# A change to a kernel

A Trainium2 kernel in Tile. Each change is traced through the code before it is run; then its result is given, and at the end why.

## The inputs

From the reference program:

~~~python
D_MODEL = 1024
BATCH = 1
SEQ = 256
DEPTH = 2
BRANCH_WIDTH = 512
N_BRANCHES = 3
SWA_Q_HEADS = 8
SWA_KV_HEADS = 2
SWA_GROUP = SWA_Q_HEADS // SWA_KV_HEADS
SWA_HEAD_DIM = BRANCH_WIDTH // SWA_Q_HEADS
WINDOW = 128
N_BUCKETS = 32
MAX_DISTANCE = 128
CONV_CHANNELS = BRANCH_WIDTH
CONV_WIDTH = 31
MLA_HEADS = 8
MLA_Q_RANK = 256
MLA_KV_RANK = 128
MLA_NOPE_DIM = 64
MLA_ROPE_DIM = 32
MLA_V_DIM = BRANCH_WIDTH // MLA_HEADS
ROPE_THETA = 10000.0
Q_BLOCK = 128
D_FF = 4 * D_MODEL
EPS = 1e-6
NEG_INF = -1e30
IN_SPLIT_SIZES = (
    SWA_Q_HEADS * SWA_HEAD_DIM,
    SWA_KV_HEADS * SWA_HEAD_DIM,
    SWA_KV_HEADS * SWA_HEAD_DIM,
    2 * CONV_CHANNELS,
    MLA_Q_RANK,
    MLA_KV_RANK,
    MLA_ROPE_DIM,
    N_BRANCHES * D_MODEL,
)
IN_COLS = sum(IN_SPLIT_SIZES)
IN_SPLIT_POINTS = tuple(sum(IN_SPLIT_SIZES[: i + 1]) for i in range(len(IN_SPLIT_SIZES) - 1))
GRID_W = 64
CTX_LEN = 256
RET_HEADS = 4
RET_DK = 128
RET_DV = 128
RET_CHUNK = 128
NA_HEADS = 8
def setup_inputs(seed=0):
    out = dict(first_inputs(seed))
    for name, value in second_inputs(seed + 1).items():
        if name != "x":
            out[name + "_2"] = value
    return out
def setup_inputs(seed=0):
    import zlib
    import numpy as np
    out = dict(_drawn_inputs(seed))
    spreads = {}
    factors = {'swa_sinks': 7.705,
     'g_q_norm': 8.0,
     'g_kv_norm': 4.817,
     'b_dw': 2.871,
     'b_conv_ln': 5.753,
     'ctx_2': 3.421,
     'b_mod_2': 5.042,
     'ab_log_decay_2': 28.64,
     'ab_rpb_2': 64.0,
     'pool_scale_2': 5.812,
     'moe_b_r1_2': 40.706,
     'moe_b_r2_2': 46.406}
    for name, (base, spread) in spreads.items():
        noise = np.random.default_rng([zlib.crc32(name.encode()), seed]).standard_normal(out[name].shape)
        drawn = base * np.exp(spread * noise) if base else spread * noise
        out[name] = jnp.asarray(drawn.astype(out[name].dtype))
    for name, factor in factors.items():
        out[name] = (out[name] * factor).astype(out[name].dtype)
    return out
~~~

## The kernel

This version passes the check below. Parts that the changes do not touch are left out, as marked.

~~~python
import math
from contextlib import ExitStack
import numpy as np
import concourse.bass as bass
import concourse.tile as tile
from concourse import mybir
F32 = mybir.dt.float32
F32R = mybir.dt.float32r
BF16 = mybir.dt.bfloat16
U32 = mybir.dt.uint32
I32 = mybir.dt.int32
AF = mybir.ActivationFunctionType
# ... lines 13 to 20 left out
def _rope_cols():
    half = 16
    freqs = np.exp(np.float32(-math.log(10000.0)) * np.arange(half, dtype=np.float32) / np.float32(half))
# ... lines 24 to 52 left out
def pack(items):
    off, parts, o = {}, [], 0
    for n, a in items:
# ... lines 56 to 58 left out
        parts.append(a.astype(np.float32) if a.dtype != np.float32 else a)
# ... lines 60 to 113 left out
def pool_bands():
    s = np.arange(256)[:, None]
    bands = []
    for w in (2, 4, 8, 16):
        lo, hi, r = pool_counts(w)
        m = np.where((s >= lo) & (s < hi), r, 0.0) - (s == np.arange(256))
        bands.append(np.stack([m[:128, :136], m[128:, 120:]]))
# ... lines 121 to 227 left out
class K:
# ... lines 229 to 234 left out
    def pool(self, st, name, bufs=1, **kw):
# ... lines 236 to 254 left out
        nc.tensor.matmul(ps, wh, xh, start=start, stop=False, skip_group_check=True)
        nc.tensor.matmul(ps, wh, xl, start=False, stop=False, skip_group_check=True)
        nc.tensor.matmul(ps, wl, xh, start=False, stop=stop, skip_group_check=True)
    def mmt(self):
        return self.pmm.tile([128, 2, 256], F32, name="mm")
# ... lines 260 to 323 left out
    def s256(self, name, bufs=1):
# ... lines 325 to 352 left out
    def a4(self, name, tag, bufs, shape=(128, 4, 256), dt=F32):
# ... lines 354 to 385 left out
    def t5_bias(self):
# ... lines 387 to 415 left out
        for i in range(3):
# ... lines 417 to 423 left out
            parts.append(bd.rearrange("p g h -> p (g h)"))
# ... lines 425 to 460 left out
        ps = self.smt()
# ... lines 462 to 496 left out
        ps = self.smt()
# ... lines 498 to 509 left out
        ps = self.proj([t["wcq"][l]], xg, blocks=2, width=256, kh=8)[0]
# ... lines 511 to 513 left out
        for b, ps in enumerate(banks):
# ... lines 515 to 575 left out
        live = set(range(len(gens)))
# ... lines 577 to 584 left out
    def attend(self, qk, nkeys, scale, bias, sink, pv):
# ... lines 586 to 589 left out
        for g in range(2):
# ... lines 591 to 615 left out
            for kt in range(nkeys // 128):
# ... lines 617 to 621 left out
                sbs.append(sb)
# ... lines 623 to 625 left out
    def swa(self, l, qT, kT, vr):
        nc, P = self.nc, self.P
        yh, yl = self.ytile("yah"), self.ytile("yal")
        sink = P("sink")[:, l * 8:l * 8 + 8]
        for blk in range(2):
# ... lines 631 to 643 left out
            self.split_to(yps.rearrange("p (a b) -> p a b", a=4), hi=yh[:, :, sl], lo=yl[:, :, sl])
            yield
        return yh, yl
# ... lines 647 to 655 left out
        ps = self.smt()
# ... lines 657 to 693 left out
    def mla(self, l):
        nc, C = self.nc, self.C
        qf, kf, vr = self.qf, self.kf, self.vr
        yh, yl = self.ytile("ych"), self.ytile("ycl")
        for blk in range(2):
# ... lines 699 to 711 left out
            self.split_to(yps, hi=yh[:, :, sl], lo=yl[:, :, sl])
            yield
        return yh, yl
# ... lines 715 to 729 left out
    def conv_tail(self, l, acc):
        nc, P = self.nc, self.P
        ps = self.smt()
# ... lines 733 to 739 left out
        ps = self.smt()
# ... lines 741 to 752 left out
        yh, yl = self.ytile("ybh"), self.ytile("ybl")
        self.split_to(acc, 0.5, hi=yh, lo=yl)
        return yh, yl
    def mlp(self, l):
# ... lines 757 to 770 left out
        def down(g, h):
            for half in range(2):
                src = t["wdn"][l, g * 512:(g + 1) * 512, :].rearrange("(p j) c -> p j c", j=4)[:, 2 * half:2 * half + 2, :]
                wh, wl = self.load_w(src.rearrange("p j c -> p (j c)"))
                for jj in range(2):
                    j = half * 2 + jj
# ... lines 777 to 781 left out
        ps = self.mmt()
# ... lines 783 to 902 left out
        for b, ps in enumerate(self.rows_proj(src(0), x)):
            nc.vector.tensor_copy(kc[:, b, :], ps)
        for b, ps in enumerate(self.rows_proj(src(1), x)):
# ... lines 906 to 925 left out
        for b, ps in enumerate(self.proj(src(2), x)):
            nc.vector.tensor_copy(self.nkc[:, 2 * b:2 * b + 2, :], ps)
        self.nvc = self.pbn.tile([128, 2, 512], F32, name="nvc")
        for b, ps in enumerate(self.rows_proj(src(3), x)):
# ... lines 930 to 933 left out
        for b, ps in enumerate(banks):
# ... lines 935 to 950 left out
        for b, ps in enumerate(self.proj(src(6), x)):
            nc.vector.tensor_copy(nqT[:, 2 * b:2 * b + 2, :], ps)
        nkT = self.n4("nkT")
        for b, ps in enumerate(self.proj(src(2), x)):
            nc.vector.tensor_copy(nkT[:, 2 * b:2 * b + 2, :], ps)
        nv = self.n4("nv", (128, 2, 512))
        for b, ps in enumerate(self.rows_proj(src(3), x)):
# ... lines 958 to 1010 left out
        ps = self.smt()
# ... lines 1012 to 1016 left out
        ps = self.smt()
# ... lines 1018 to 1020 left out
        ps = self.smt()
# ... lines 1022 to 1056 left out
    def state(self, i, j, mu, r, ps, order=(0, 1, 2, 3)):
# ... lines 1058 to 1076 left out
    def na(self, nqT, nkT, nv):
        nc = self.nc
        yt = lambda n: self.pby.tile([128, 4, 256], F32R, name=n, tag="nay")
        yh, yl = yt("nah"), yt("nal")
# ... lines 1081 to 1100 left out
        def back(u):
# ... lines 1102 to 1105 left out
            P = Ps.pop(u)
# ... lines 1107 to 1115 left out
            if h == 7:
                sl = slice(blk * 128, (blk + 1) * 128)
                self.split_to(yps[blk], hi=yh[:, :, sl], lo=yl[:, :, sl])
# ... lines 1119 to 1125 left out
        return yh, yl
    def retention(self, rq, rk, rv, rg):
# ... lines 1128 to 1142 left out
        def back(h):
            att, qd = parts.pop(h)
# ... lines 1145 to 1173 left out
        yh, yl = (self.pby.tile([128, 4, 256], F32R, name=n, tag="rty") for n in ("rth", "rtl"))
        for b in range(2):
# ... lines 1176 to 1179 left out
            self.split_to(ps, hi=yh[:, :, sl], lo=yl[:, :, sl])
        return yh, yl
# ... lines 1182 to 1194 left out
    def pool_mixer(self):
# ... lines 1196 to 1205 left out
        def window(g):
# ... lines 1207 to 1212 left out
            zs[g] = self.hdp.tile([128, 2, 256], F32, name="plz", tag="hT" if g % 2 else "hd")
# ... lines 1214 to 1232 left out
    def moe(self, l, halves=(0, 1)):
# ... lines 1234 to 1248 left out
        psl = self.smt()
        for b in range(2):
            nc.tensor.transpose(psl[:, b * 40:b * 40 + 40], lT[:, b * 128:(b + 1) * 128], self.ident[0:40, 0:40])
        rc, lgt, nr = self.rc[l], sm("lgt", 40), sm("nr", 40)
        for b in range(2):
            V.tensor_scalar(nr[:, b], rc[:, 0], nm[:, b:b + 1], None, op0=ALU.mult)
            V.tensor_add(nr[:, b], nr[:, b], rc[:, 1])
        for b in range(2):
            V.scalar_tensor_tensor(lgt[:, b], psl[:, b * 40:b * 40 + 40], r[:, b:b + 1], nr[:, b], op0=ALU.mult, op1=ALU.add)
        tr = self.trp.tile([128, 2, 1024], F32, name="tr")
        for c in halves:
            for b in range(2):
                nc.scalar.activation(tr[:, b].rearrange("p (k a) -> p k a", k=8)[:, :, c * 64:(c + 1) * 64],
                                     banks[b][c].rearrange("p (a k) -> p k a", k=8), AF.Identity, bias=nm[:, b:b + 1],
                                     scale=r[:, b:b + 1])
        def top(x, n, name):
            m8, i8, ix = sm(name + "m", 8), sm(name + "i", 8, U32), sm(name + "x", n)
            for b in range(2):
                V.max(m8[:, b], x[:, b])
                V.max_index(i8[:, b], m8[:, b], x[:, b])
            V.tensor_copy(ix, i8[:, :, 0:n])
            return m8, ix
        gm, gi = top(lgt[:, :, 0:8], 1, "g")
        off, le = sm("off", 4), sm("le", 32)
        for b in range(2):
            V.tensor_scalar(off[:, b], iota[:, 0:4], gi[:, b], -1.0e38, op0=ALU.not_equal, op1=ALU.mult)
        for b in range(2):
            V.tensor_tensor(le[:, b].rearrange("p (g e) -> p g e", g=4), lgt[:, b, 8:40].rearrange("p (g e) -> p g e", g=4),
                            off[:, b, :, None].to_broadcast([128, 4, 8]), op=ALU.add)
        em, ei = top(le, 2, "e")
        A, o2 = sm("selA", 32, BF16), sm("o2", 32)
        for b in range(2):
            V.tensor_scalar(o2[:, b], iota[:, 0:32], ei[:, b, 1:2], None, op0=ALU.is_equal)
        for b in range(2):
            V.scalar_tensor_tensor(A[:, b], iota[:, 0:32], ei[:, b, 0:1], o2[:, b], op0=ALU.is_equal, op1=ALU.add)
        ps = self.smt()
        nc.tensor.matmul(ps[:, 0:64], self.trib, A.rearrange("p b e -> p (b e)"), start=True, stop=False, skip_group_check=True)
        nc.tensor.matmul(ps[:, 32:64], self.oneb, A[:, 0], start=False, stop=True, skip_group_check=True)
        pos = sm("pos", 32)
        V.tensor_scalar(pos, A, -1.0, 1000.0, op0=ALU.add, op1=ALU.mult)
        V.tensor_add(pos, pos, ps[:, 0:64].rearrange("p (b e) -> p b e", b=2))
        dms = [None] * 16
        def dispatch(p):
            d = self.dmp.tile([128, 2, 2, 64], F32, name="Dm")
            V.tensor_tensor(d, CC("iota")[:, None, None, 0:64].to_broadcast([128, 2, 2, 64]),
                            pos[:, :, 2 * p:2 * p + 2, None].to_broadcast([128, 2, 2, 64]), op=ALU.is_equal)
            dms[p] = d.rearrange("p b e s -> p b (e s)")
        xsel, sct, wsl = [None] * 16, [None] * 16, [None] * 16
        def gather(p):
            dispatch(p)
            xsel[p] = self.xsp.tile([128, 8, 128], F32, name="xs")
        def gather_half(p, h):
            ps = self.pmod.tile([128, 4, 128], F32, name="mod") if h else self.mmt().rearrange("p a b -> p (a b)").rearrange(
                "p (k s) -> p k s", k=4)
            for k in range(4):
                kk = h * 4 + k
                for b in range(2):
                    nc.tensor.matmul(ps[:, k, :], tr[:, b, kk * 128:(kk + 1) * 128], dms[p][:, b], start=(b == 0),
                                     stop=(b == 1))
            ab = self.mod2[l]
            for k in range(4):
                kk = h * 4 + k
                if k % 2:
                    nc.scalar.activation(xsel[p][:, kk, :], ps[:, k, :], AF.Identity, bias=ab[:, 1, kk:kk + 1],
                                         scale=ab[:, 0, kk:kk + 1])
                else:
                    V.tensor_scalar(xsel[p][:, kk, :], ps[:, k, :], ab[:, 0, kk:kk + 1], ab[:, 1, kk:kk + 1], op0=ALU.mult,
                                    op1=ALU.add)
        def scatter(p):
            d = dms[p]
            ps = self.pmod.tile([128, 2, 256], F32, name="mod")
            for b in range(2):
                nc.tensor.transpose(ps[:, 0, b * 128:(b + 1) * 128], d[:, b], self.ident)
            for b in range(2):
                nc.tensor.matmul(ps[:, 1, 0:2], d[:, b], comb[:, b, 2 * p:2 * p + 2], start=(b == 0), stop=(b == 1),
                                 skip_group_check=True)
            s = self.scp.tile([128, 256], F32R, name="sct")
            w = self.scp.tile([128, 1], F32, name="wsl")
            V.tensor_copy(s, ps[:, 0, :])
            V.tensor_copy(w[0:64], ps[0:64, 1, 0:1])
# ... lines 1329 to 1334 stand in the diff
            for j in range(2):
                ps = flat(self.mmt())
                for k in range(8):
                    for e in range(2):
                        mm = nc.tensor.matmul(ps[e * 64:(e + 1) * 64, :], x[:, k, e * 64:(e + 1) * 64],
                                         wts[l, p][j][e][k // 4][:, (k % 4) * 512:(k % 4 + 1) * 512], start=(k == 0),
# ... lines 1341 to 1346 stand in the diff
            hd = self.hdp.tile([128, 512], F32, name="hd")
            nc.scalar.activation(th, g, AF.Tanh, scale=0.5)
            V.scalar_tensor_tensor(th, th, 1.0, g, op0=ALU.add, op1=ALU.mult)
            V.scalar_tensor_tensor(hd.rearrange("p (k a) -> p a k", k=4), th.rearrange("p (a k) -> p a k", k=4), 0.5,
                                   u.rearrange("p (a k) -> p a k", k=4), op0=ALU.mult, op1=ALU.mult)
            return hd
        gather(0)
        gather_half(0, 0)
        gather_half(0, 1)
        hd = gateup(0)
        ge, gs, w1, w2 = sm("ge", 4), sm("gs", 1), sm("w1", 1), sm("w2", 1)
        V.tensor_sub(ge, lgt[:, :, 0:4], bc(gm[:, :, 0:1], 4))
        nc.scalar.activation(ge, ge, AF.Exp)
        V.tensor_reduce(gs, ge, axis=AX.X, op=ALU.add)
        V.reciprocal(gs, gs)
        V.tensor_sub(w2, em[:, :, 1:2], em[:, :, 0:1])
        nc.scalar.activation(w2, w2, AF.Exp)
        V.tensor_scalar(w1, w2, 1.0, None, op0=ALU.add)
        V.reciprocal(w1, w1)
        V.tensor_mul(w1, w1, gs)
        V.tensor_mul(w2, w2, w1)
        comb = sm("comb", 32)
        for b in range(2):
            V.tensor_scalar(comb[:, b], iota[:, 0:32], ei[:, b, 0:1], w1[:, b], op0=ALU.is_equal, op1=ALU.mult)
        V.tensor_mul(o2, o2, bc(w2, 32))
        V.tensor_add(comb, comb, o2)
        scatter(0)
        self.state(l, 0, mu, r, self.pmod.tile([128, 2, 256], F32, name="mod"))
        ps = self.smt()
        nc.tensor.matmul(ps[:, 0:32], self.oneb, A[:, 0], start=True, stop=False)
        nc.tensor.matmul(ps[:, 0:32], self.oneb, A[:, 1], start=False, stop=True)
        ov = sm("ov", 32)
        V.scalar_tensor_tensor(ov, pos, 63.5, comb, op0=ALU.is_ge, op1=ALU.mult)
        cnt = self.sp.tile([128, 1], F32, name="cnt")
        V.tensor_reduce(cnt, ps[:, 0:32], axis=AX.X, op=ALU.max)
        cnti = self.sp.tile([128, 1], I32, name="cnti")
        V.tensor_copy(cnti, cnt)
        cnts = self.cnts = self.sp.tile([128, 32], I32, name="cnts")
        V.tensor_copy(cnts, ps[:, 0:32])
        acc = [self.smt() for _ in range(3)] + [self.pmd.tile([128, 512], F32, name="md")]
        acc = [a.rearrange("p (a b) -> p a b", a=2) for a in acc]
        def down(p, hd):
            ps = flat(self.mmt())
            for k in range(4):
                mm = nc.tensor.transpose(ps[:, k * 128:(k + 1) * 128], hd[:, k * 128:(k + 1) * 128], self.ident)
            hT = self.hdp.tile([128, 4, 128], F32, name="hT")
            nc.scalar.copy(hT.rearrange("p a b -> p (a b)"), ps)
            if p < 15:
                with tc.issue_after(mm.ins):
                    gather_half(p + 1, 1)
            for half in range(2):
                ps = flat(self.mmt())
                for k in range(4):
# ... lines 1400 to 1410 stand in the diff
                    o = acc[dd // 2][:, dd % 2, :]
                    nc.tensor.matmul(o, yh[:, cs], sct[p], start=(p == 0 and dd % 2 == 0), stop=False, skip_group_check=True)
                    nc.tensor.matmul(o, yl[:, cs], sct[p], start=False, stop=(p == 15), skip_group_check=True)
        for p in range(16):
            if p:
                hd = gateup(p)
            with tc.issue_after(self.after):
                if p:
                    scatter(p)
                if p < 15:
                    gather(p + 1)
                    gather_half(p + 1, 0)
            down(p, hd)
            if p != 5:
                self.load()
            if p == 2 and l == 0:
                self.pool_prep()
            if p == 5:
                rv = nc.values_load(cnti[0:1, 0:1], min_val=0, max_val=256)
                with tc.If(rv > 64):
                    self.overflow(l, ov, cnts, tr)
                self.load()
            if p == 14 and l == 1:
                self.gb = self.trp.tile([128, 2, 1024], F32, name="gb", tag="tr")
                nc.scalar.dma_start(self.gb, t["lnout"][None].broadcast_to([128, 2, 1024]))
        for k in range(8):
            V.scalar_tensor_tensor(self.xT[:, k, :], acc[k // 2][:, k % 2, :], m[:, 40 + k:41 + k], self.xT[:, k, :],
                                   op0=ALU.mult, op1=ALU.add)
    def load(self, n=1):
        t, nc = self.t, self.nc
        for _ in range(n):
            g = self.nload
            if g == 96:
                return
            self.nload += 1
            l, p, j = g // 48, g // 3 % 16, g % 3
            name, k = (("wg", 8), ("wu", 8), ("wdn2", 4))[j]
            if p > 1 and j == 0:
                self.rv = [nc.values_load(self.cnts[0:1, 2 * p + e:2 * p + e + 1], engines=[mybir.EngineType.SP], min_val=0,
                                          max_val=256) for e in range(2)]
            w = [[None, None], [None, None]]
            cols = j == 2 and p == 15
            for i, (e, h) in enumerate(((0, 0), (1, 0), (0, 1), (1, 1)) if cols else ((0, 0), (0, 1), (1, 0), (1, 1))):
                i += g % 4 * 4
                v = t[name][l, 2 * p + e].rearrange("(p k) c -> p k c", k=k)
                if len(self.mws) == i:
                    self.mws.append((self.mwp if i < 12 else self.mwq).tile([128, 2048], F32, name="mw", tag=f"mw{i}"))
                wt = w[e][h] = self.mws[i]
                v = v[:, :, h * 512:(h + 1) * 512] if cols else v[:, h * k // 2:(h + 1) * k // 2, :]
                nc.sync.dma_start(wt.rearrange("p (k c) -> p k c", k=4 if cols else k // 2), v,
                                  **(dict(cond=self.rv[e] > 0) if COND and p > 1 else {}))
            self.wts.setdefault((l, p), []).append(w)
    def open_mw(self):
        st = self.smw = ExitStack()
        self.mwp = self.pool(st, "mwp", 1, side="right")
        self.wts, self.mws, self.nload = {}, [], 0
    def open_c(self):
        st = self.sc = ExitStack()
        pc = self.pc = self.pool(st, "pc")
        self.CC = self.const(pc, consts_c(), "cc", "cC", self.nc.gpsimd)
        self.trib, self.oneb = (pc.tile([128, 128], BF16, name=n) for n in ("trib", "oneb"))
        self.nc.vector.tensor_copy(self.trib, self.CC("tri"))
        self.nc.vector.tensor_copy(self.oneb, self.ones)
        self.xsp = self.pool(st, "xsp", 2)
        self.trp = self.pool(st, "trp", 1)
        self.dmp = self.pool(st, "dmp", 3)
        self.scp = self.pool(st, "scp", 3)
        self.hdp = self.pool(st, "hdp", 1)
        self.yp = self.pool(st, "yp", 2)
        self.sp = self.pool(st, "sp3", 1)
        if NMW > 12:
            self.mwq = self.pool(self.smw, "mwq", 1, side="right")
            self.load()
    def overflow(self, l, ov, cnts, tr):
        nc, t, tc = self.nc, self.t, self.tc
        V = nc.vector
        m = self.mc[l]
        flat = lambda ps: ps.rearrange("p a b -> p (a b)")
        ps = flat(self.mmt())
        for b in range(2):
            nc.tensor.transpose(ps[0:32, b * 128:(b + 1) * 128], ov[:, b, :], self.ident)
        ovT = self.yp.tile([32, 256], F32, name="ovT", tag="yh")
# ... lines 1493 to 1502 left out
        with tc.For_i(0, 32, 1) as i:
            c = self.yp.tile([1, 1], I32, name="ovc", tag="yh")
            nc.sync.dma_start(c, t["scr_cnt"][:, bass.ds(i, 1)])
            rv = nc.values_load(c, min_val=0, max_val=256)
            with tc.If(rv > 64):
                row = self.yp.tile([128, 256], F32, name="ovr", tag="yh")
                nc.sync.dma_start(row, t["scr_ov"][bass.ds(i, 1), :].broadcast_to([128, 256]))
                hid = [self.yp.tile([128, 2, 256], F32, name="ohd", tag="yl") for _ in range(2)]
                for c in range(4):
                    pg = self.mmt()
                    for j, src in enumerate((t["wg"], t["wu"])):
                        v = src[l, bass.ds(i, 1), :, c * 128:(c + 1) * 128].rearrange("o (p k) c -> p (o k) c", k=8)
                        for kh in range(2):
                            w = self.hdp.tile([128, 4, 128], F32, name="ow", tag="hT")
# ... lines 1517 to 1526 left out
                for d in range(4):
                    ps = self.mmt()
                    for c in range(4):
                        wd = self.hdp.tile([128, 256], F32, name="owd", tag="hT")
# ... lines 1531 to 1603 left out
~~~

## The check

Each version is built for the chip and then run in the instruction-level simulator with its race detector on. The run must end, and the outputs must be finite and agree with the reference within bounds. A version can fail by a data race, a semaphore race, a deadlock, NaN or inf, wrong values, a read of memory that it has not written, or a refusal by the build. The simulator fills memory that was never written with NaN and refuses most reads of bytes that still belong to an earlier tile. Tile gives a tile its slot at its first write; tiles of one tag take their slots in the order in which the code first writes them, while other ready work may be reordered; a deadlock over slots is found when the kernel is built.

## Change 1, to the kernel above

~~~diff
--- before.py
+++ after.py
@@ -1329,6 +1329,7 @@
             V.tensor_copy(w[64:128], ps[64:128, 1, 1:2])
             sct[p], wsl[p] = s, w
         wts = self.wts
+        late = []
         def gateup(p):
             x = xsel[p]
             outs = []
@@ -1341,6 +1342,9 @@
                                          stop=(k == 7), skip_group_check=True)
                 outs.append(ps)
                 self.load()
+                if late:
+                    self.after = mm.ins
+                    combine()
             self.after = mm.ins
             g, u = outs
             th = self.hdp.tile([128, 512], F32, name="th")
@@ -1400,11 +1404,19 @@
                     for e in range(2):
                         o = k * 512 if p == 15 else (k % 2) * 1024 + half * 512
                         w = wts[l, p][2][e][half if p == 15 else k // 2]
-                        nc.tensor.matmul(ps[e * 64:(e + 1) * 64, :], hT[:, k, e * 64:(e + 1) * 64], w[:, o:o + 512],
+                        mm = nc.tensor.matmul(ps[e * 64:(e + 1) * 64, :], hT[:, k, e * 64:(e + 1) * 64], w[:, o:o + 512],
                                          start=(k == 0), stop=(k == 3), skip_group_check=True)
                 yh = self.yp.tile([128, 512], F32R, name="yh")
                 yl = self.yp.tile([128, 512], F32R, name="yl")
                 self.split_to(ps, wsl[p], hi=yh, lo=yl)
+                late.append((p, half, yh, yl))
+            self.after = mm.ins
+            combine()
+            if p in (5, 15):
+                combine()
+        def combine():
+            p, half, yh, yl = late.pop(0)
+            with tc.issue_after(self.after):
                 for d in range(4):
                     dd = half * 4 + d
                     cs = slice(d * 128, (d + 1) * 128)
~~~

### Trace

1. The hunks, in order.
 - Hunk 1 adds the Python list `late` in `moe`, fresh for each layer.
 - Hunk 2, in `gateup`: after each of the two j-groups and its `self.load()`, a non-empty `late` sets `self.after = mm.ins` and calls `combine()`.
 - Hunk 3, in `down`: binds `mm` to the down matmuls and queues `(p, half, yh, yl)` in place of the immediate accumulation. After both halves it sets `self.after`, combines once, and once more for p of 5 and 15. The d-loop moves into `combine()` under `tc.issue_after(self.after)`.
 - Touched: yp tags `yh`/`yl` (2 slots each), scp tag `sct` (3 slots), the four `acc` PSUM tiles, TensorE order. No new tile, no new shape, no growth in space.

2. Names and scoping. `combine` is defined after `gateup`, and `gateup(0)` runs before that definition. With `late = []` at that moment, `if late:` is false and the name is not looked up. By `gateup(1)` the def has been executed, since it stands before `for p in range(16)`. `late` is only appended to and popped, so no function makes it local. Inside `combine`, `p, half, yh, yl = late.pop(0)` supplies `p`, `half`, `yh` and `yl`; `acc` and `sct` come from the enclosing function. The d-loop's 16 spaces of indentation sit correctly under a `with` at 12.

3. The queue by hand.
 - p=0: `down(0)` appends (0,0) and (0,1); one combine pops (0,0); `late` holds (0,1).
 - p=1: `gateup(1)` j=0 pops (0,1); at j=1 the list is empty. `down(1)` again leaves (1,1).
 - p=5: `gateup(5)` pops (4,1); `down(5)` combines both; the list is empty. `gateup(6)` finds nothing.
 - p=15: `gateup(15)` pops (14,1); `down(15)` combines both.
 Thirty-two appends meet thirty-two pops, and the list is empty when `acc` is read into `self.xT`.

4. Does the right `sct` get read? `combine` uses `sct[p]` with the popped p. For (0,1), run inside `gateup(1)`, that is `sct[0]`, written by `scatter(0)`. `scatter(1)` comes after `gateup(1)` and takes another of three slots. `sct[3]` is the first to need slot 0; by then the last reader of `sct[0]` has been traced in `gateup(1)`. There is no read of a later tile's bytes.

5. Slots of yh and yl. In `down(p)` half 0 takes slot 0 and half 1 slot 1. `down(p+1)` half 0 needs slot 0, whose readers are the combine at the end of `down(p)`. Half 1 needs slot 1, whose readers are the combine inside `gateup(p+1)`, ahead of `down(p+1)` in the code. At most two generations are live, and two slots exist. Neither release depends on a later yh write.

6. Can the ordering edges close a cycle? The combine at the end of `down(p)` must follow the last down matmul of half 1. That matmul needs `hT`, the weights and an `mm` PSUM slot. The slot is freed by a reader such as `split_to` of an earlier tile. The split of (p,0) needs the yh slot freed by the combine of (p-1,0), already behind the matmuls of `down(p-1)`. The deferred combine follows the j=0 matmuls of `gateup(p+1)`; those need `xsel[p+1]`, weights and an `mm` slot, none of which waits for that combine. Every edge points backward in the code. The size of the `mm` pool is left out, but the sequence of `mmt()` calls is unchanged, and no holder of an `mm` tile now has a reader behind a combine: `ps` is read by `split_to`, still in place.

7. Is `mm.ins` the intended instruction? In `down` the transposes set `mm` first, and `with tc.issue_after(mm.ins)` for `gather_half` stands before the half loop, so it still names the last transpose. In `gateup`, `mm` is the last j=0 matmul when the deferred combine is traced. After the loop the old `self.after = mm.ins` resets it to the last j=1 matmul, which `scatter` and `gather` use as before. All these instructions are TensorE, the engine of the combine matmuls.

8. Accumulation in PSUM. Half 0 has dd 0 to 3, banks `acc[0]` and `acc[1]`; half 1 has dd 4 to 7, `acc[2]` and `acc[3]`. `start=(p == 0 and dd % 2 == 0)` fires once per bank, before the odd dd writes its other 256 columns. The Trainium skill's PSUM page says `first_mm` clears the bits of the whole 2 KiB bank on the written quadrants and that a matmul without it overwrites where the bit is clear. So the odd dd overwrites and later p add. Each bank still gets p in order 0 to 15. The gate and up matmuls now interleaved with these target live `mm` tiles, which cannot share those banks, so their starts clear nothing of `acc`.

9. First write of `acc[2]` and `acc[3]`. A slot is given at the first write, now in `gateup(1)` rather than `down(0)`. Does another `smt` or `md` tile get in between? Between the two points stand `self.load()` and the j=0 group of `gateup(1)`, which uses `mmt()`. The printed lines have no other `smt` writer there; `pool_prep` comes only at p=2. Order within the tag is still acc0, acc1, acc2.

10. The conditional at p=5. `overflow` takes tiles of tags `yh` and `yl`, several in a loop. A pending (5,1) would hold a slot whose reader is traced after the If. `if p in (5, 15): combine()` runs the second combine before `with tc.If(rv > 64)`, so both slots have all readers ahead of the block.

11. `pool_prep` at p=2, l=0 runs with (2,1) pending. Its body is left out. Were it to use the yp tags, the pending slot's reader in `gateup(3)` does not visibly need anything it makes; the visible pool code takes `hd`/`hT` from hdp.

12. Weight buffers. `load()` calls keep their places relative to the readers of `wts`: the down matmuls read `wts[l, p][2]` at the same point, and `combine` reads no `mw` tile. The single-slot reuse is unchanged.

13. Values: operands, dtypes (`yh`, `yl`, `sct` F32R) and per-bank order are the same, so the arithmetic is the same. A later use of `self.after` outside `moe` is not printed; it would then name a down matmul, still a valid TensorE instruction.

14. Weighing. The riskiest new access is the deferred read of `yh`, `yl` and `sct[p]` in `gateup(p+1)`; `late.pop(0)` ahead of `down(p+1)`, with two yp and three scp slots, closes it, and the flush at p=5 closes the If. No fault is found; the forecast is a pass, with slight doubt for left-out code.

Verdict before the run: it passes the check (chance of passing: 90 in 100).

### Result

The version passed the check.

## Why change 1 passed

A near version deadlocked:

~~~text
DeadlockException: Deadlock detected!
Tile Dm_13130 (needed by I-13131, InstTensorTensor from kernel.py::1293) is waiting for a slot of tag 'Dm' (without tag= or offset=, a tile's tag is its name) of pool 'dmp' (bufs=3); all of that tag's slots are held by Dm_12369, Dm_12812, Dm_12971.
Tile ovT_12457 (needed by I-12453, BassTileConditionalBlock from kernel.py::1442) is waiting for a slot of tag 'yh' of pool 'yp' (bufs=2); only 1 of that tag's slots is held (by yh_12427), but this control-flow block can't start until as many are free as its body uses.
If the tiles on a line above must be live at the same time, raise bufs= for their tag or give some of them another tag.
[cut]
~~~

From that version to this one:

~~~diff
--- before.py
+++ after.py
@@ -1413,5 +1413,5 @@
             self.after = mm.ins
             combine()
-            if p == 15:
+            if p in (5, 15):
                 combine()
         def combine():
~~~

The easiest place to break was the `tc.If(rv > 64)` block at p=5. `overflow` draws tiles from yp's tags, such as `ovT` with `tag="yh"` and the `ohd` pair with `tag="yl"`, while the change leaves one `(p, 1)` entry pending after most `down(p)` calls. The line `if p in (5, 15):` runs a second `combine()` in `down(5)`, so the last reader of both halves' `yh` and `yl` is traced before the block.

The near version had `if p == 15:` there. Its `(5, 1)` entry would be combined only in `gateup(6)`, traced after the block. The message reports one `yh` slot held, by yh_12427, and states the deciding rule: the control-flow block "can't start until as many are free as its body uses". yh_12427 is likely the pending `(5, 1)` tile; the message does not name its reader. The exact edge that keeps that reader behind the block is likewise not printed. The `Dm` line is likely a consequence, since the two versions differ only in that condition.

Elsewhere the queue is safe: `late.pop(0)` in `gateup(p + 1)` reads `(p, 1)` before `down(p + 1)` rewrites its slot of two, and `sct[p]` has three. The deadlock was found at build, so no program reached a chip.

The trace in hindsight. The forecast was right. Step 10 decided it: it named the pending `(5, 1)`, the `yh` and `yl` tiles of `overflow`, and the flush before the block, which the near version's message bears out for `yh`; it names no `yl` tile. One clause of step 6 is false: "no holder of an `mm` tile now has a reader behind a combine" overlooks `gateup`, where the j=0 tile `g` is an `mm` tile that `nc.scalar.activation(th, g, AF.Tanh, scale=0.5)` reads after the deferred combine has been traced. This does no harm, since that activation needs nothing from the combine and `combine()` takes no `mm` slot. The recount of step 3 holds: 32 appends; 14 pops in `gateup` (p = 1 to 15 without 6), 16 plus 2 in `down`, so 32. Steps 6, 11 and 13 lean on left-out lines: the size of the `mm` pool, the body of `pool_prep`, and later uses of `self.after`. The pass settles these for the check: no slot cycle and no wrong value came from them. It settles nothing about the chip.

To carry over. When a change defers the reader of a pooled tile across loop trips, check whether a control-flow block that uses the same tag stands between write and reader, and that the deferred work is flushed before it.
